# Weight hi/lo split divided between the scalar and GpSimd engines, with separate high and low semaphores and a reshaped output-projection loop

A Trainium2 kernel in raw Bass, reviewed for correctness before it was run.

## The reference

~~~python
import math
import jax, jax.numpy as jnp
from jax import lax
import numpy as np
D_MODEL = 1024
BATCH = 1
SEQ = 1024
DEPTH = 1
M_HEADS = 4
M_QK_DIM = 128
M_V_DIM = 256
M_QK = M_HEADS * M_QK_DIM
M_WIDTH = M_HEADS * M_V_DIM
M_CHUNK = 64
CONV_WIDTH = 4
A_HEADS = 8
A_HEAD_DIM = 64
A_V_DIM = 2 * A_HEAD_DIM
A_QK = A_HEADS * 2 * A_HEAD_DIM
A_WIDTH = A_HEADS * A_V_DIM
Q_BLOCK = 128
ROPE_THETA = 500000.0
ROPE_DIMS = A_HEAD_DIM // 4
EPS = 1e-6
SPLIT_SIZES = (2 * M_QK, M_WIDTH, 4 * M_HEADS, M_WIDTH, M_WIDTH, A_QK, A_QK, A_WIDTH, A_WIDTH, 2 * D_MODEL)
IN_COLS = sum(SPLIT_SIZES)
kernel_name = "hybrid_mlstm_diffattn_gated_block"
def _rmsnorm(x, g):
    xf = x.astype(jnp.float32)
    y = xf * lax.rsqrt(jnp.mean(xf * xf, axis=-1, keepdims=True) + EPS)
    return (y * g.astype(jnp.float32)).astype(x.dtype)
def _rope_partial(x):
    S = x.shape[-2]
    half = ROPE_DIMS // 2
    inv = ROPE_THETA ** (-jnp.arange(0, ROPE_DIMS, 2, dtype=jnp.float32) / ROPE_DIMS)
    ang = jnp.arange(S, dtype=jnp.float32)[:, None] * inv[None, :]
    cos, sin = jnp.cos(ang), jnp.sin(ang)
    xf = x.astype(jnp.float32)
    x1, x2, rest = xf[..., :half], xf[..., half:ROPE_DIMS], xf[..., ROPE_DIMS:]
    out = jnp.concatenate([x1 * cos - x2 * sin, x2 * cos + x1 * sin, rest], axis=-1)
    return out.astype(x.dtype)
def _centred_dwconv(x, w, b):
    C = x.shape[-1]
    left = CONV_WIDTH // 2
    y = lax.conv_general_dilated(x, w[:, None, :].astype(x.dtype), window_strides=(1,),
                                 padding=[(left, CONV_WIDTH - 1 - left)],
                                 dimension_numbers=('NWC', 'WIO', 'NWC'), feature_group_count=C)
    return y + b.astype(x.dtype)
def _mlstm_chunkwise(q, k, v, i_pre, log_f):
    N, H, S, dk = q.shape
    dv = v.shape[-1]
    L = M_CHUNK
    nc = S // L
    f32 = jnp.float32
    q = q.astype(f32) * (dk ** -0.5)
    def chunk(t):
        return jnp.moveaxis(t.astype(f32).reshape(t.shape[:2] + (nc, L) + t.shape[3:]), 2, 0)
    qc, kc, vc, ic = chunk(q), chunk(k), chunk(v), chunk(i_pre)
    ac = jnp.cumsum(chunk(log_f), axis=-1)
    causal = jnp.tril(jnp.ones((L, L), dtype=bool))
    def body(carry, xs):
        C, n, m = carry
        qb, kb, vb, ib, ab = xs
        D = ab[..., :, None] - ab[..., None, :] + ib[..., None, :]
        D = jnp.where(causal, D, -jnp.inf)
        inter = ab + m[..., None]
        mj = jnp.maximum(inter, jnp.max(D, axis=-1))
        w_inter = jnp.exp(inter - mj)
        s = jnp.einsum('nhjd,nhsd->nhjs', qb, kb) * jnp.exp(D - mj[..., None])
        num = w_inter[..., None] * jnp.einsum('nhjd,nhde->nhje', qb, C) + jnp.einsum('nhjs,nhse->nhje', s, vb)
        den = w_inter * jnp.einsum('nhjd,nhd->nhj', qb, n) + jnp.sum(s, axis=-1)
        h = num / jnp.maximum(jnp.abs(den), jnp.exp(-mj))[..., None]
        A = ab[..., -1]
        g = A[..., None] - ab + ib
        m_new = jnp.maximum(A + m, jnp.max(g, axis=-1))
        wk = jnp.exp(g - m_new[..., None])
        decay = jnp.exp(A + m - m_new)
        C_new = decay[..., None, None] * C + jnp.einsum('nhs,nhsd,nhse->nhde', wk, kb, vb)
        n_new = decay[..., None] * n + jnp.einsum('nhs,nhsd->nhd', wk, kb)
        return (C_new, n_new, m_new), h
    init = (jnp.zeros((N, H, dk, dv), f32), jnp.zeros((N, H, dk), f32), jnp.zeros((N, H), f32))
    _, hs = lax.scan(body, init, (qc, kc, vc, ic, ac))
    return jnp.moveaxis(hs, 0, 2).reshape(N, H, S, dv)
def _diff_attention(q, k, v, lam):
    B, H, _, S, dh = q.shape
    nb = S // Q_BLOCK
    scale = dh ** -0.5
    qb = jnp.moveaxis(q.reshape(B, H, 2, nb, Q_BLOCK, dh), 3, 0)
    def block(qblk):
        s = jnp.einsum('bhcqd,bhckd->bhcqk', qblk, k).astype(jnp.float32) * scale
        p = jax.nn.softmax(s, axis=-1)
        a = p[:, :, 0] - lam * p[:, :, 1]
        return jnp.einsum('bhqk,bhke->bhqe', a, v.astype(jnp.float32))
    out = lax.map(block, qb)
    return jnp.moveaxis(out, 0, 2).reshape(B, H, S, 2 * dh).astype(v.dtype)
def _layer(x, layer_idx, pre_g, w_in, conv_w, conv_b, gate_b, m_norm_g, lambda_qk, a_norm_g,
           w_branch_m, w_branch_a, b_merge, w_out, post_g):
    B, S, _ = x.shape
    xn = _rmsnorm(x, pre_g)
    proj = xn @ w_in
    cuts = [int(c) for c in np.cumsum(SPLIT_SIZES)[:-1]]
    m_qk, m_v, m_g, m_o, m_z, a_q, a_k, a_v, a_z, g_merge = jnp.split(proj, cuts, axis=-1)
    m_qk = jax.nn.silu(_centred_dwconv(m_qk, conv_w, conv_b))
    mq, mk = jnp.split(m_qk, 2, axis=-1)
    mq = mq.reshape(B, S, M_HEADS, M_QK_DIM).transpose(0, 2, 1, 3)
    mk = mk.reshape(B, S, M_HEADS, M_QK_DIM).transpose(0, 2, 1, 3)
    mv = m_v.reshape(B, S, M_HEADS, M_V_DIM).transpose(0, 2, 1, 3)
    gates = (m_g.reshape(B, S, 4, M_HEADS) + gate_b).astype(jnp.float32).transpose(2, 0, 3, 1)
    i_fw, f_fw, i_bw, f_bw = gates[0], gates[1], gates[2], gates[3]
    q2 = jnp.concatenate([mq, jnp.flip(mq, 2)], axis=0)
    k2 = jnp.concatenate([mk, jnp.flip(mk, 2)], axis=0)
    v2 = jnp.concatenate([mv, jnp.flip(mv, 2)], axis=0)
    i2 = jnp.concatenate([i_fw, jnp.flip(i_bw, -1)], axis=0)
    lf2 = jax.nn.log_sigmoid(jnp.concatenate([f_fw, jnp.flip(f_bw, -1)], axis=0))
    h2 = _mlstm_chunkwise(q2, k2, v2, i2, lf2)
    h = h2[:B] + jnp.flip(h2[B:], 2)
    h = _rmsnorm(h.transpose(0, 2, 1, 3), m_norm_g.reshape(M_HEADS, M_V_DIM)).astype(x.dtype)
    h_a = jax.nn.sigmoid(m_o) * h.reshape(B, S, M_WIDTH) * jax.nn.silu(m_z)
    aq = _rope_partial(a_q.reshape(B, S, A_HEADS, 2, A_HEAD_DIM).transpose(0, 2, 3, 1, 4))
    ak = _rope_partial(a_k.reshape(B, S, A_HEADS, 2, A_HEAD_DIM).transpose(0, 2, 3, 1, 4))
    av = a_v.reshape(B, S, A_HEADS, A_V_DIM).transpose(0, 2, 1, 3)
    lam_init = 0.8 - 0.6 * math.exp(-0.3 * layer_idx)
    lq = lambda_qk.astype(jnp.float32)
    lam = jnp.exp(jnp.sum(lq[0] * lq[1])) - jnp.exp(jnp.sum(lq[2] * lq[3])) + lam_init
    o = _diff_attention(aq, ak, av, lam)
    o = _rmsnorm(o, a_norm_g).astype(jnp.float32) * (1.0 - lam_init)
    o = o.astype(x.dtype).transpose(0, 2, 1, 3).reshape(B, S, A_WIDTH)
    h_b = o * jax.nn.silu(a_z)
    g = jax.nn.sigmoid(g_merge + b_merge)
    g_a, g_b = jnp.split(g, 2, axis=-1)
    y = g_a * (h_a @ w_branch_m) + g_b * (h_b @ w_branch_a)
    out = y @ w_out
    return x + _rmsnorm(out, post_g)
def setup_inputs(seed: int = 0) -> dict:
    key = jax.random.key(seed)
    ks = jax.random.split(key, 16)
    f32 = jnp.float32
    nrm = lambda k, shp, s: (jax.random.normal(k, shp, f32) * s)
    x = nrm(ks[0], (BATCH, SEQ, D_MODEL), 1.0)
    pre_norm_g = 1.0 + nrm(ks[1], (DEPTH, D_MODEL), 0.02)
    w_in = nrm(ks[2], (DEPTH, D_MODEL, IN_COLS), D_MODEL ** -0.5)
    conv_w = nrm(ks[3], (DEPTH, CONV_WIDTH, 2 * M_QK), CONV_WIDTH ** -0.5)
    conv_b = nrm(ks[4], (DEPTH, 2 * M_QK), 0.02)
    f_base = jnp.linspace(3.0, 6.0, M_HEADS, dtype=f32)
    zero = jnp.zeros((M_HEADS,), f32)
    gate_base = jnp.stack([zero, f_base, zero, f_base])[None]
    gate_b = gate_base + nrm(ks[5], (DEPTH, 4, M_HEADS), 0.1)
    m_norm_g = 1.0 + nrm(ks[6], (DEPTH, M_WIDTH), 0.02)
    lambda_qk = nrm(ks[7], (DEPTH, 4, A_HEAD_DIM), 0.1)
    a_norm_g = 1.0 + nrm(ks[8], (DEPTH, A_V_DIM), 0.02)
    w_branch_m = nrm(ks[9], (DEPTH, M_WIDTH, D_MODEL), M_WIDTH ** -0.5)
    w_branch_a = nrm(ks[10], (DEPTH, A_WIDTH, D_MODEL), A_WIDTH ** -0.5)
    b_merge = nrm(ks[11], (DEPTH, 2 * D_MODEL), 0.02)
    w_out = nrm(ks[12], (DEPTH, D_MODEL, D_MODEL), D_MODEL ** -0.5)
    post_norm_g = 1.0 + nrm(ks[13], (DEPTH, D_MODEL), 0.02)
    return {"x": x, "pre_norm_g": pre_norm_g, "w_in": w_in, "conv_w": conv_w, "conv_b": conv_b,
            "gate_b": gate_b, "m_norm_g": m_norm_g, "lambda_qk": lambda_qk, "a_norm_g": a_norm_g,
            "w_branch_m": w_branch_m, "w_branch_a": w_branch_a, "b_merge": b_merge, "w_out": w_out,
            "post_norm_g": post_norm_g}
def reference(x, pre_norm_g, w_in, conv_w, conv_b, gate_b, m_norm_g, lambda_qk, a_norm_g,
              w_branch_m, w_branch_a, b_merge, w_out, post_norm_g):
    for l in range(DEPTH):
        x = _layer(x, l, pre_norm_g[l], w_in[l], conv_w[l], conv_b[l], gate_b[l], m_norm_g[l],
                   lambda_qk[l], a_norm_g[l], w_branch_m[l], w_branch_a[l], b_merge[l], w_out[l],
                   post_norm_g[l])
    return x
_drawn_inputs = setup_inputs
def setup_inputs(seed=0):
    import zlib
    import numpy as np
    out = dict(_drawn_inputs(seed))
    spreads = {}
    factors = {'conv_b': 7.969, 'm_norm_g': 7.125, 'a_norm_g': 4.69, 'b_merge': 8.0, 'post_norm_g': 3.88}
    for name, (base, spread) in spreads.items():
        noise = np.random.default_rng([zlib.crc32(name.encode()), seed]).standard_normal(out[name].shape)
        drawn = base * np.exp(spread * noise) if base else spread * noise
        out[name] = __import__('jax').numpy.asarray(drawn.astype(out[name].dtype))
    for name, factor in factors.items():
        out[name] = (out[name] * factor).astype(out[name].dtype)
    return out
~~~

## The kernel before

This version passed the check below.

Parts that the change does not touch are left out, as marked.

~~~python
import math
from contextlib import ExitStack
import numpy as np
import concourse.bass as bass
from concourse import mybir
P = 128
D = 1024
S = 1024
KT = D // P
ST = S // P
HALF = 512
MH, MQK, MV = 4, 128, 256
NC = S // P
AH, AD, AV = 8, 64, 128
CONV = 4
THETA, ROPE = 500000.0, AD // 4
EPS = 1e-6
LAM_INIT = 0.8 - 0.6 * math.exp(-0.3 * 0)
MASKED = -1e30
SPLITS = (2 * MH * MQK, MH * MV, 4 * MH, MH * MV, MH * MV, 2 * AH * AD, 2 * AH * AD, AH * AV, AH * AV, 2 * D)
C_MQK, C_MV, C_MG, C_MO, C_MZ, C_AQ, C_AK, C_AV, C_AZ, C_GM, IN_COLS = (
    int(c) for c in np.cumsum((0,) + SPLITS))
G_M = 8
G_A = G_M + 8 * MH
G_GL = G_A + 4 * (AH - 1)
G_G = G_GL + 4
G_FA = G_G + 8
G_FB = G_FA + KT
G_O = G_FB + KT
G_END = G_O + KT
F32 = mybir.dt.float32
F32R = mybir.dt.float32r
ALU = mybir.AluOpType
ACT = mybir.ActivationFunctionType
AX_X = mybir.AxisListType.X
PASSES = ((0, 0), (0, 1), (1, 0))
SPLIT_K = 2
K_ID, K_REV, K_MASK, K_COS, K_SIN = 0, P, 2 * P, 4 * P, 4 * P + S
K_END = 4 * P + 2 * S
Q_M, Q_B, Q_WINTER, Q_EMJ, Q_WK = range(5)
ROWS = 32 + MH
V_CW, V_CB, V_MG = 0, CONV * 2 * MH, (CONV + 1) * 2 * MH
V_BM, V_AG, V_ROWS = V_MG + KT, V_MG + 3 * KT, V_MG + 3 * KT + 1
PREP_DVE = ("wg_zero", "wg_hi", "wg_lo", "ident_r", "mask_r", "vecs", "conv0", "again", "bmerge", "pick",
# ... lines 45 to 47 left out
PREP_ACT = ("lam_exp", "exp_f", "ln_f", "decay", "w_inter", "emj", "w_k")
N_SMALL = 13
# ... lines 50 to 57 left out
V_ROUND = (0, 3)
# ... lines 59 to 63 left out
def hybrid_block(nc, x, pre_norm_g, w_in, conv_w, conv_b, gate_b, m_norm_g, lambda_qk, a_norm_g,
                 w_branch_m, w_branch_a, b_merge, w_out, post_norm_g, consts, out):
    ctx = ExitStack()
    with ctx:
        def sb(name, shape, dt=F32, at=ctx):
            return at.enter_context(nc.sbuf_tensor(name, shape, dt))
        def sem(name):
            return ctx.enter_context(nc.semaphore(name))
        def signal(name, per_head=1, base=0):
            return Signal(sem(name), per_head, base)
        spill_m = nc.dram_tensor("spill_m", [2, KT, P, S], F32, kind="Internal").ap()
        spill_a = nc.dram_tensor("spill_a", [2, KT, P, S], F32, kind="Internal").ap()
        spill_g = nc.dram_tensor("spill_g", [2 * KT, P, S], F32, kind="Internal").ap()
# ... lines 77 to 191 left out
        o_scope.close()
        ys, orow = hT, ya
        outT = [qkf[:, 0], qkf[:, 1]]
        post_bc, junk_row = fw, fb
        ps = ctx.enter_context(nc.psum_tensor("ps", [P, 8, HALF], F32))
        x_loaded = [sem(f"x_loaded{i}") for i in range(4)]
        first_loaded = sem("first_loaded")
        small_loaded = sem("small_loaded")
        rope_loaded = sem("rope_loaded")
        raw_loaded = [sem(f"raw_loaded{i}") for i in range(2)]
        spilled_m = [sem(f"spilled_m{i}") for i in range(2)]
        spilled_a = sem("spilled_a")
        h_loaded = [sem("h_m_loaded"), sem("h_a_loaded")]
        g_spilled = [sem(f"g_spilled{i}") for i in range(2)]
        g_loaded = [sem(f"g_loaded{i}") for i in range(2)]
        res_loaded = sem("res_loaded")
        stored = sem("stored")
        step_begun = sem("step_begun")
        w_split = sem("w_split")
        proj_done = sem("proj_done")
        proj_read = sem("proj_read")
        consts_set = sem("consts_set")
        x_stat = sem("x_stat")
        x_scaled = sem("x_scaled")
        x_tr = sem("x_transposed")
        x_hi = sem("x_hi")
        x_lo = sem("x_lo")
        prep_pe = sem("prep_pe")
        prep_dve = sem("prep_dve")
        prep_act = sem("prep_act")
        pads_set = sem("pads_set")
        hcols = signal("hcols", 4)
        score_done = signal("score_done", 8)
        diag_done = signal("diag_done", 8)
        w_done = signal("w_done", 8)
        ptf_done = signal("ptf_done", 8)
        pthi_done = signal("pthi_done", 8)
# ... lines 229 to 283 left out
        y_hi = sem("y_hi")
        y_lo = sem("y_lo")
        post_loaded = sem("post_loaded")
        o_tr = sem("o_tr")
        o_squares = sem("o_squares")
        o_sums = sem("o_sums")
        o_rows = sem("o_rows")
        o_stat = sem("o_stat")
        o_out = sem("o_out")
        block = ctx.enter_context(nc.Block())
        def tile_no(base, per_head, h, j):
            return per_head * h + (base + j), (base + j) % 2
        @block.sync
        def _(sp):
            def load_weights(base, per_head, h, j, src, col0):
                assert per_head % 2 == 0
                g, b = tile_no(base, per_head, h, j)
                if not (isinstance(g, int) and g < 2):
                    sp.wait_ge(w_split, 2 * g - 2)
                    if not isinstance(g, int):
                        sp.sem_inc(step_begun, 1)
                sp.dma_start(raw[b][:], src[:, :, bass.ds(col0, P)]).then_inc(raw_loaded[b], 16)
            for t in range(4):
                sp.dma_start(xin[t], x_v[t]).then_inc(x_loaded[t], 16)
                if t == 0:
                    sp.dma_start(ident[:], consts[:, K_ID:K_ID + P]).then_inc(first_loaded, 16)
                    sp.dma_start(pre_bc[:], pre_norm_g[0].partition_broadcast(P)).then_inc(first_loaded, 16)
            small = [
                (wg[:], w_in_v[:, :, C_MG:C_MG + 16]),
                (vrows[V_CW:V_CB, :], conv_w[0].rearrange("w (j p) -> (w j) p", p=P)),
                (vrows[V_CB:V_MG, :], conv_b[0].rearrange("(j p) -> j p", p=P)),
                (vrows[V_MG:V_BM, :], m_norm_g[0].rearrange("(j p) -> j p", p=P)),
                (vrows[V_BM:V_AG, :], b_merge[0].rearrange("(j p) -> j p", p=P)),
                (vrows[V_AG:V_ROWS, :], a_norm_g),
                *((gbias[64 * kind + 32 * r:64 * kind + 32 * r + MH, :],
                   gate_b[0, 2 * r + kind:2 * r + kind + 1, :].rearrange("g h -> h g"))
                  for r in range(2) for kind in range(2)),
# ... lines 321 to 324 left out
            for dst, src in small:
                sp.dma_start(dst, src, allow_slow_non_contiguous=True).then_inc(small_loaded, 16)
            assert len(small) == N_SMALL
            for j in range(2):
# ... lines 329 to 338 left out
            def m_head(h, last):
# ... lines 340 to 347 left out
                else:
                    for j, c in enumerate((C_AQ, C_AK, C_AV, C_AZ)):
                        load_weights(G_M, 8, h, 4 + j, w_in_v, c)
            with sp.Fori(0, MH - 1) as h:
                m_head(h, False)
            m_head(MH - 1, True)
            def store_a(h, n):
                sp.wait_ge(a_olo.sem, a_olo.after(h, n))
                sp.dma_start(spill_a[:, bass.ds(h, 1), :, 2 * n * P:2 * (n + 1) * P].rearrange(
                    "i one p s -> p i (one s)"), osp[:].bitcast(F32)).then_inc(spilled_a, 16)
            def double_keys(hh):
                own = (slice(0, AD), slice(AD, P))
                for c in range(2):
                    sp.wait_ge(a_qk_lo.sem, a_qk_lo.after(hh, c))
                    sp.dma_start(ks[own[1 - c], c].bitcast(F32), ks[own[c], c].bitcast(F32)).then_inc(k_doubled, 16)
            def a_tiles(h, first):
                for j, c in enumerate((C_AQ, C_AK, C_AV, C_AZ)):
# ... lines 365 to 367 left out
                    if not first:
                        store_a(h - 1, j)
            a_tiles(0, True)
            with sp.Fori(1, AH - 1) as h:
                a_tiles(h, False)
            for i in range(4):
                load_weights(G_GL, 0, 0, i, w_in_v, C_GM + (4 + i) * P)
# ... lines 375 to 389 left out
            for j in range(2):
                load_h(0, j)
            with sp.Fori(1, 4) as c:
                for j in range(2):
                    load_weights(G_G, 2, c, j, w_in_v, C_GM + (8 + j) * P + 2 * P * c)
# ... lines 395 to 398 left out
            def branch(n, base, weights, first):
                with sp.Fori(first, KT // 2) as c:
                    for j in range(2):
                        load_weights(base, 2, c, j, weights, 2 * P * c + j * P)
# ... lines 403 to 415 left out
            for j in range(2):
                load_weights(G_O, 0, 0, j, wo_v, j * P)
            sp.wait_ge(proj_done, 2 * G_O)
            def load_residual(t):
                sp.dma_start(xres[:, bass.ds(t, 1)].rearrange("p one d -> p (one d)"),
                             x_v[bass.ds(t, 1)].rearrange("one p d -> (one p) d")).then_inc(res_loaded, 16)
            for j in range(2):
                load_residual(j)
            sp.wait_ge(f_y, KT)
            sp.dma_start(post_bc[:], post_norm_g[0].partition_broadcast(P)).then_inc(post_loaded, 16)
            with sp.Fori(1, KT // 2) as c:
                for j in range(2):
                    load_weights(G_O, 2, c, j, wo_v, c * 2 * P + j * P)
                    load_residual(2 * c + j)
            for t in range(ST):
                sp.wait_ge(o_out, t + 1)
                sp.dma_start(out_v[t], orow[:, t]).then_inc(stored, 16)
            sp.wait_ge(stored, 16 * ST)
        @block.gpsimd
        def _(pool):
            def split_weights(base, per_head, h, j):
                g, b = tile_no(base, per_head, h, j)
                pool.wait_ge(raw_loaded[b], 16 * ((per_head // 2) * h + ((base + j) // 2 + 1)))
                if not (isinstance(g, int) and g < 2):
                    pool.wait_ge(proj_done, 2 * g - 2)
                for k in range(0, KT, SPLIT_K):
                    ks_ = slice(k, k + SPLIT_K)
                    hi = pool.tensor_tensor(wsp[b][:, 0, ks_], raw[b][:, ks_],
                                            ones[:, 0:1].unsqueeze(2).to_broadcast([P, SPLIT_K, P]), ALU.mult)
                hi.then_inc(w_split, 1)
                pool.wait_ge(w_split, 2 * g + 1)
                for k in range(0, KT, SPLIT_K):
                    ks_ = slice(k, k + SPLIT_K)
                    lo = pool.tensor_tensor(wsp[b][:, 1, ks_], raw[b][:, ks_], wsp[b][:, 0, ks_].bitcast(F32),
                                            ALU.subtract)
                lo.then_inc(w_split, 1)
            def rope(hh, n):
                for half in range(2):
                    cols = slice(half * HALF, (half + 1) * HALF)
                    turn = 4 * hh + (n + half)
                    pool.wait_ge(shuf_done, turn + 1)
                    own, other = qkf[:, n // 2, cols], (rawa, rawb)[n // 2][:, cols]
                    pool.tensor_tensor(own, own, cos[:, cols], ALU.mult).then_inc(rope_done, 1)
                    pool.tensor_tensor(other, other, sin[:, cols], ALU.mult).then_inc(rope_done, 1)
                    pool.wait_ge(rope_done, 3 * turn + 2)
                    pool.tensor_tensor(own, own, other, ALU.add).then_inc(rope_done, 1)
            def with_rope(base, per_head, h, j, hh):
                split_weights(base, per_head, h, j)
                split_weights(base, per_head, h, j + 1)
                split_weights(base, per_head, h, j + 2)
                rope(hh, 0)
                split_weights(base, per_head, h, j + 3)
                rope(hh, 2)
            pool.wait_ge(consts_set, 2)
            for j in range(G_M):
                split_weights(0, 0, 0, j)
            pool.wait_ge(rope_loaded, 16 * 2)
            with pool.Fori(0, MH - 1) as h:
                for j in range(8):
                    split_weights(G_M, 8, h, j)
            for j in range(4):
                split_weights(G_M, 8, MH - 1, j)
            for j in range(4, 8):
                split_weights(G_M, 8, MH - 1, j)
            rope(0, 0)
            pool.wait_ge(rope_done, 3 * 1 + 3)
            pool.sem_inc(rope_done, 6)
            with pool.Fori(0, AH - 1) as h:
                with_rope(G_A, 4, h, 0, h + 1)
            with pool.Fori(0, (G_END - G_GL) // 2) as c:
                for j in range(2):
                    split_weights(G_GL, 2, c, j)
        @block.tensor
        def _(pe):
            def proj_half(base, per_head, h, j, half, moving=xs, amid=None, amid_at=KT // 2, begin=0, end=KT):
                g, b = tile_no(base, per_head, h, j)
                if half == 0 and begin == 0:
                    pe.wait_ge(w_split, 2 * g + 2)
                if begin == 0 and not is_zero(g):
                    pe.wait_ge(proj_read, 2 * g + half - 1)
                cols = slice(half * HALF, (half + 1) * HALF)
                for k in range(begin, end):
                    if amid is not None and k == amid_at:
                        amid()
                    for n, (wl, xl) in enumerate(PASSES):
                        mm = pe.matmul(ps[:, half, :], wsp[b][:, wl, k, :], moving[:, xl, k, cols],
                                       start=(k == 0 and n == 0), stop=(k == KT - 1 and n == 2))
                if end == KT:
                    mm.then_inc(proj_done, 1)
            def product(dst, st, mv, start=True, stop=True):
                for n, (a, b) in enumerate(PASSES):
                    mm = pe.matmul(dst, st(a), mv(b), start=(start and n == 0), stop=(stop and n == 2))
                return mm
            def product_exact(dst, st, mv_one):
                for a in range(2):
                    mm = pe.matmul(dst, st(a), mv_one, start=(a == 0), stop=(a == 1))
# ... lines 512 to 527 left out
            for half in range(2):
                for k in range(KT):
                    for n, (wl, xl) in enumerate(PASSES):
                        mm = pe.matmul(ps[:, 6 + half, :], wgs[:, wl, k, :],
                                       xs[:, xl, k, half * HALF:(half + 1) * HALF],
                                       start=(k == 0 and n == 0), stop=(k == KT - 1 and n == 2))
            mm.then_inc(prep_pe, 1)
            for j in range(6):
# ... lines 536 to 538 left out
            for m in range(MH):
                for r in range(2):
                    at = 256 + 2 * NC * m + NC * r
                    mm = pe.matmul(ps[:, 7, at:at + NC], pick[:, r, m, :], r_dec[:], start=True, stop=True)
            mm.then_inc(prep_pe, 1)
            pe.wait_ge(prep_act, prep_act_at("w_k"))
# ... lines 545 to 552 left out
            pe.matmul(ps[:, 7, 0:NC * 5 * MH], rev[:], colrev[:].rearrange("p c q m -> p (c q m)"),
                      start=True, stop=True).then_inc(prep_pe, 1)
            def tr_round(h, k, srcs, first=False):
                bank = (7, 2)[k % 2]
                if not first:
# ... lines 558 to 561 left out
            def k_rounds(h):
                pe.wait_ge(conv_dve.sem, conv_dve.after(h + 1, 13))
                for i in range(2):
                    tr_round(h, 6 + i, [qkf[:, 1, c * P:(c + 1) * P] for c in range(4 * i, 4 * i + 4)])
            def v_rounds(h, e, first=False):
                g, _ = tile_no(G_M, 8, h, 6 + e)
                pe.wait_ge(proj_read, 2 * g + 2)
# ... lines 569 to 572 left out
            def m_scores(h, t):
# ... lines 574 to 583 left out
                pe.matmul(ps[:, 2, 2 * P:4 * P], ones[:], dg[:].rearrange("p r j -> p (r j)"),
                          start=False, stop=True).then_inc(score_done.sem, 1)
            def m_products(h, t):
                if t > 0:
# ... lines 588 to 638 left out
            def a_scores(h, q):
# ... lines 640 to 642 left out
                for c in range(2):
# ... lines 644 to 651 left out
                    mm.then_inc(a_score.sem, 1)
            def a_round(h, k, srcs, first=False):
                if not first:
                    pe.wait_ge(a_tr_read.sem, a_tr_read.after(h, k) - 1)
# ... lines 656 to 672 left out
            def squares(h, n):
                pe.wait_ge(a_osq.sem, a_osq.after(h, n))
                pe.matmul(ps[:, 7, 2 * P:4 * P], ones[:], osq[:], start=True, stop=True).then_inc(a_ss.sem, 1)
            def a_head(h, first, last):
                def filler(n, amid=None, begin=0, end=KT):
# ... lines 678 to 726 left out
            def out_rows(c, par):
                for i in range(2):
                    pe.wait_ge(proj_read, 2 * (G_O + c) + i + 1)
                    if not is_zero(c):
                        pe.wait_ge(o_squares, 2 * c + i - 1)
# ... lines 732 to 752 left out
        def _(dve):
# ... lines 754 to 758 left out
            dve.memset(eps[:], EPS).then_inc(consts_set, 1)
            dve.memset(ones[:], 1.0).then_inc(consts_set, 1)
            dve.memset(rawa[:], 0.0).then_inc(consts_set, 1)
            dve.memset(r_reset[:], 1.0).then_inc(consts_set, 1)
# ... lines 763 to 766 left out
            dve.wait_ge(consts_set, 4)
            dve.tensor_copy(ones_r[:], ones[:, 0:2]).then_inc(consts_set, 1)
            starts = r_reset[:].rearrange("m (c j) -> m c j", j=P)[:, :, 0]
            dve.memset(starts, 0.0).then_inc(consts_set, 1)
# ... lines 771 to 949 left out
            def m_step(h, t):
# ... lines 951 to 959 left out
                if t < NC - 1:
                    dve.wait_ge(kwhi_done.sem, kwhi_done.after(h, t))
                    for r in range(2):
                        lo = dve.scalar_tensor_tensor(kw[:, 1, r], kseq[:, chunk(r, t)], hc[:, 8 * r + t, Q_WK:Q_WK + 1],
                                                      kw[:, 0, r].bitcast(F32), ALU.mult, ALU.subtract)
                    lo.then_inc(kwlo_done.sem, 1)
                if t == 1:
                    clear_pads()
# ... lines 968 to 1124 left out
            def maxima(h, q):
                for c in range(2):
                    dve.wait_ge(a_score.sem, a_score.after(h, 2 * q + c))
                    dve.tensor_reduce(nmax[:, q % 2, c:c + 1], ps[:, 2 + 2 * c:4 + 2 * c, :].rearrange("p b k -> p (b k)"),
                                      AX_X, ALU.max, negate=True).then_inc(a_max.sem, 1)
            def a_low_round(h, k, dst):
                dve.wait_ge(a_tr_hi.sem, a_tr_hi.after(h, k))
# ... lines 1132 to 1150 left out
            def a_head(h, first, last):
# ... lines 1152 to 1157 left out
                for q in range(ST):
# ... lines 1159 to 1185 left out
                    if q == 7:
                        o_out_gate(h, 2)
                        o_out_low(h, 2)
                    if not last and q in (1, 3):
                        shuffle(h + 1, q - 1)
                    if q == 1:
# ... lines 1192 to 1194 left out
                    if q % 2 == 1:
                        o_square(h, q // 2)
            a_head(0, True, False)
            with dve.Fori(1, AH - 1) as h:
                a_head(h, False, False)
            a_head(AH - 1, False, True)
            o_out_gate(AH - 1, 3)
            o_out_low(AH - 1, 3)
            def merge(n, base):
                with dve.Fori(0, KT // 2) as c:
                    for par in range(2):
                        i = KT * n + 2 * c + par
# ... lines 1207 to 1211 left out
                        dve.scalar_tensor_tensor(fw[:], z, 0.0, fw[:], ALU.min, ALU.subtract).then_inc(f_logsig, 1)
                        g, _ = tile_no(base, 2, c, par)
                        dve.wait_ge(proj_read, 2 * g + 2)
                        dve.wait_ge(f_act, 3 * i + 3)
# ... lines 1216 to 1232 left out
            def rows(c, par):
                for i in range(2):
                    dve.wait_ge(o_tr, 2 * c + i + 1)
                    dst = orow[:, 4 * i:4 * i + 4, bass.ds(c * P, P)]
                    gain = post_bc[:, bass.ds(c * P, P)].unsqueeze(1).to_broadcast([P, 4, P])
                    dve.tensor_tensor(dst, ps[:, 2 + 2 * par + i, :].rearrange("p (t s) -> p t s", t=4), gain,
                                      ALU.mult).then_inc(o_rows, 1)
                dve.wait_ge(o_squares, 2 * c + 2)
                dve.wait_ge(o_sums, c + 1)
                dve.tensor_tensor(row_sums[:], row_sums[:], tile_sums[:, par], ALU.add).then_inc(o_sums, 1)
            with dve.Fori(0, KT // 2) as c2:
                for par in range(2):
                    rows(2 * c2 + par, par)
            dve.wait_ge(res_loaded, 16 * ST)
            dve.wait_ge(o_stat, 2)
            dve.wait_ge(o_rows, 2 * KT)
            for t in range(ST):
                dve.scalar_tensor_tensor(orow[:, t], orow[:, t], tail_stat[:, t:t + 1], xres[:, t],
                                         ALU.mult, ALU.add).then_inc(o_out, 1)
        @block.scalar
        def _(act):
            def mark(ins, name):
                assert name in PREP_ACT
                ins.then_inc(prep_act, 1)
            def read_half(base, per_head, h, j, half, dst, scale=1.0, bias=None):
                g, _ = tile_no(base, per_head, h, j)
                act.wait_ge(proj_done, 2 * g + half + 1)
                if bias is None:
                    act.activation(dst, ps[:, half, :], ACT.Copy, scale=scale).then_inc(proj_read, 1)
                else:
                    act.activation(dst, ps[:, half, :], ACT.Identity, bias=bias).then_inc(proj_read, 1)
            def exp_ln(t, sig, waits_own):
                act.activation(t, t, ACT.Exp).then_inc(sig, 1)
                act.wait_ge(sig, waits_own)
                act.activation(t, t, ACT.Ln, bias=1.0).then_inc(sig, 1)
            act.preload_act_table_set("natural_log_exp_and_others")
            for i in range(2):
                act.sem_inc(spilled_m[i], 16)
            act.sem_inc(spilled_a, 16)
            def x_high(t):
                for i in range(2):
                    act.wait_ge(x_tr, 2 * t + i + 1)
                    act.activation(xs[:, 0, 4 * i:4 * i + 4, t * P:(t + 1) * P],
                                   ps[:, 2 + 2 * (t % 2) + i, :].rearrange("p (k s) -> p k s", k=4),
                                   ACT.Copy).then_inc(x_hi, 1)
            act.wait_ge(consts_set, 1)
            for t in range(ST):
                act.wait_ge(x_loaded[t % 4], 16 * (t // 4 + 1))
                act.activation(rawb[:], xin[t % 4], ACT.Square, accum_out=xstat[:, 0, t:t + 1]).then_inc(x_stat, 1)
                act.wait_ge(x_stat, 3 * t + 1)
# ... lines 1283 to 1295 left out
            def qk_high(hn, j):
                act.wait_ge(conv_dve.sem, conv_dve.after(hn, 12 + j))
                act.activation((qT, kT)[j][:, 0], qkf[:, j], ACT.Copy).then_inc(qk_hi.sem, 1)
            def read_conv(base, per_head, h, hn, j, tile):
                for half in range(2):
# ... lines 1301 to 1304 left out
            def k_rows(h):
                for i in range(2):
                    act.wait_ge(tr_done.sem, tr_done.after(h, 6 + i))
                    act.activation(kseq[:, 4 * i:4 * i + 4], ps[:, (7, 2)[i], :].rearrange("p (c d) -> p c d", c=4),
                                   ACT.Copy).then_inc(tr_read.sem, 1)
            def v_high(h, e):
                for i in range(2):
                    act.wait_ge(tr_done.sem, tr_done.after(h, 4 + 4 * e + i))
                    act.activation(vS[:, 0, 4 * i:4 * i + 4, e * P:(e + 1) * P],
                                   ps[:, (7, 2)[i], :].rearrange("p (c d) -> p c d", c=4),
                                   ACT.Copy).then_inc(tr_hi.sem, 1)
            def read_gate(base, per_head, h, j, half, n, buf, bias):
                if half == 0 and not (isinstance(n, int) and n < 2):
                    act.wait_ge(g_spilled[j % 2], 16 * ((KT + 4) // 2 - 2 + h if not isinstance(n, int) else n // 2))
                read_half(base, per_head, h, j, half, buf[:, j % 2, half * HALF:(half + 1) * HALF], bias=bias)
                if half == 1:
                    g, _ = tile_no(base, per_head, h, j)
                    act.wait_ge(proj_read, 2 * g + 2)
                    act.dma_start(spill_g[bass.ds(n, 1)].rearrange("one p s -> (one p) s"), buf[:, j % 2]) \
# ... lines 1324 to 1386 left out
            def m_step(h, t, last):
# ... lines 1388 to 1397 left out
                if t > 0:
                    act.wait_ge(intra_done.sem, intra_done.after(h, t - 1))
                act.activation(pt[:, 0], ptf[:], ACT.Copy).then_inc(pthi_done.sem, 1)
                if t < NC - 1:
                    if t > 0:
# ... lines 1403 to 1428 left out
                if t < NC - 1:
                    act.wait_ge(state_done.sem, state_done.after(h, t))
                    act.activation(cs[:, 0], cf[:], ACT.Copy).then_inc(chi_done.sem, 1)
            own = (slice(0, AD), slice(AD, P))
            def k_high(hh):
# ... lines 1434 to 1437 left out
                for c in range(2):
                    act.activation(ks[own[c], c, 0], qkf[own[c], 1], ACT.Copy).then_inc(a_qk_hi.sem, 1)
            def q_high(hh, comps=(0, 1)):
                for c in comps:
                    act.activation(qs[own[c], c], qkf[own[c], 0], ACT.Copy).then_inc(a_qk_hi.sem, 1)
            def read_rope(base, per_head, h, hh, n, half):
                if half == 0 and not is_zero(hh):
# ... lines 1445 to 1447 left out
            def m_head(h, last):
# ... lines 1449 to 1467 left out
                for e in range(2):
                    for k in (2 * e, 2 * e + 1):
                        i = k % 2
                        act.wait_ge(tr_read.sem, tr_read.after(h, k))
                        act.wait_ge(spilled_m[i], 16 * (2 * h + (e + 1)))
                        act.activation(hsp[i][:, 0], hst[:], ACT.Copy).then_inc(hsp_hi.sem, 1)
                        if k == 2 and not last:
                            conv_exp_ln(h + 1, 1)
# ... lines 1476 to 1513 left out
            def high_round(h, k, dst):
                act.wait_ge(a_tr.sem, a_tr.after(h, k))
                act.activation(dst, ps[:, 6, :].rearrange("p (k s) -> p k s", k=4), ACT.Copy).then_inc(a_tr_hi.sem, 1)
            def at_dst(q, i):
                return at_s[:, 0, 4 * i:4 * i + 4, (q % 2) * P:(q % 2 + 1) * P]
            def o_read(h, n):
                act.wait_ge(a_pv.sem, a_pv.after(h, n))
                if n > 0:
                    act.wait_ge(a_ost.sem, a_ost.after(h, 2 * (n - 1)))
                act.activation(of[:], ps[:, 7, 0:2 * P], ACT.Copy).then_inc(a_of.sem, 1)
            def o_rstd(h, n):
                act.wait_ge(a_ss.sem, a_ss.after(h, n))
# ... lines 1526 to 1530 left out
            def o_high(h, n):
                act.wait_ge(a_ost.sem, a_ost.after(h, 2 * n + 1))
                act.wait_ge(spilled_a, 16 * (4 * h + (n + 1)))
                act.activation(osp[:, 0], ost[:], ACT.Copy).then_inc(a_ohi.sem, 1)
            def a_head(h, first, last):
                def read_filler(n):
# ... lines 1537 to 1557 left out
                for q in range(ST):
                    if q % 2 == 0 and q > 0:
                        act.wait_ge(a_pv.sem, a_pv.after(h, q // 2 - 1))
                    high_round(h, round_of(q, 0), at_dst(q, 0))
# ... lines 1562 to 1565 left out
                    high_round(h, round_of(q, 1), at_dst(q, 1))
                    if q == 7 and not last:
                        q_high(h + 1, (1,))
                    if q + 1 < ST:
                        exps(h, q + 1, (1,))
                    if q == 0:
                        high_round(h, V_ROUND[1], va[:, 0, 4:8, :])
                    if q % 2 == 0 and q > 0:
                        o_rstd(h, q // 2 - 1)
                    if not last and q == 6:
                        act.wait_ge(a_score.sem, a_score.after(h, 15))
                        k_high(h + 1)
                    if q < 5:
                        read_filler(q + 1)
                    elif q > 5:
                        read_filler(q)
                    if q == 0 and not first:
                        o_high(h - 1, 3)
                    if q == 1:
# ... lines 1585 to 1592 left out
            for i in range(2):
                act.wait_ge(spilled_m[i], 16 + 16 * 2 * MH)
            a_head(0, True, False)
            with act.Fori(1, AH - 1) as h:
                a_head(h, False, False)
            a_head(AH - 1, False, True)
            o_rstd(AH - 1, 3)
            o_high(AH - 1, 3)
            with act.Fori(0, 4) as c:
                for j in range(2):
                    act.activation(fbias[:, j:j + 1], bmerge[:, bass.ds(8 + j + 2 * c, 1)], ACT.Copy).then_inc(bias_set, 1)
                    act.wait_ge(bias_set, 2 * c + (j + 1))
                    for half in range(2):
                        read_gate(G_G, 2, c, j, half, 8 + j + 2 * c, qkf, fbias[:, j:j + 1])
            def merge(n, base):
                with act.Fori(0, KT // 2) as c:
                    for par in range(2):
                        i = KT * n + 2 * c + par
                        act.wait_ge(f_product, i + 1)
                        read_half(base, 2, c, par, 0, fb[:, 0:HALF])
                        act.wait_ge(f_abs, i + 1)
                        act.activation(fw[:], fw[:], ACT.Exp).then_inc(f_act, 1)
                        act.wait_ge(f_act, 3 * i + 1)
                        act.activation(fw[:], fw[:], ACT.Ln, bias=1.0).then_inc(f_act, 1)
                        act.wait_ge(f_logsig, i + 1)
                        act.activation(fw[:], fw[:], ACT.Exp).then_inc(f_act, 1)
                        read_half(base, 2, c, par, 1, fb[:, HALF:2 * HALF])
                        if n == 1:
                            act.wait_ge(f_y, 2 * c + par + 1)
                            act.sem_inc(step_begun, 1)
                            act.activation(ys[:, 0, bass.ds(2 * c + par, 1), :].rearrange("p one s -> p (one s)"),
                                           ya[:, bass.ds(2 * c + par, 1), :].rearrange("p one s -> p (one s)"),
                                           ACT.Copy).then_inc(y_hi, 1)
            merge(0, G_FA)
            merge(1, G_FB)
            def out_tile(c, par):
                if not (isinstance(c, int) and c < 2):
                    act.wait_ge(o_tr, 2 * c - 2)
                for half in range(2):
                    act.wait_ge(proj_done, 2 * (G_O + c) + half + 1)
                    act.activation(outT[par][:, half * HALF:(half + 1) * HALF], ps[:, half, :],
                                   ACT.Copy).then_inc(proj_read, 1)
            def row_squares(c, par):
                if not (isinstance(c, int) and c < 2):
                    act.wait_ge(o_sums, c)
                for i in range(2):
                    act.wait_ge(o_rows, 2 * c + i + 1)
                    for q in range(4):
                        t = 4 * i + q
                        a = act.activation(junk_row[:, t * P:(t + 1) * P], ps[:, 2 + 2 * par + i, q * P:(q + 1) * P],
                                           ACT.Square, accum_out=tile_sums[:, par, t:t + 1])
                    a.then_inc(o_squares, 1)
            out_tile(0, 0)
            out_tile(1, 1)
            row_squares(0, 0)
            with act.Fori(1, KT // 2) as c2:
                out_tile(2 * c2, 0)
                row_squares(2 * c2 - 1, 1)
                out_tile(2 * c2 + 1, 1)
                row_squares(2 * c2, 0)
            row_squares(KT - 1, 1)
            act.wait_ge(o_sums, KT + 1)
            act.activation(tail_stat[:], row_sums[:], ACT.Ln, bias=eps[:], scale=1.0 / D).then_inc(o_stat, 1)
            act.wait_ge(o_stat, 1)
            act.activation(tail_stat[:], tail_stat[:], ACT.Exp, scale=-0.5).then_inc(o_stat, 1)
_INS = ["x", "pre_norm_g", "w_in", "conv_w", "conv_b", "gate_b", "m_norm_g", "lambda_qk", "a_norm_g",
        "w_branch_m", "w_branch_a", "b_merge", "w_out", "post_norm_g"]
def constants():
    c = np.zeros((P, K_END), np.float32)
    i = np.arange(P)
    c[:, K_ID:K_ID + P] = i[:, None] == i[None, :]
    c[:, K_REV:K_REV + P] = i[:, None] + i[None, :] == P - 1
    c[:, K_MASK:K_MASK + P] = np.where(i[:, None] > i[None, :], MASKED, 0.0)
    c[:, K_MASK + P:K_MASK + 2 * P] = np.where(i[:, None] < i[None, :], MASKED, 0.0)
    inv = np.float32(THETA) ** (-np.arange(0, ROPE, 2, dtype=np.float32) / np.float32(ROPE))
    ang = (np.arange(S, dtype=np.float32)[None, :] * inv[:, None].astype(np.float32)).astype(np.float32)
    c[:, K_COS:K_COS + S] = 1.0
    half = ROPE // 2
    for first in (0, AD):
        for part, sign in ((0, -1.0), (1, 1.0)):
            rows = slice(first + part * half, first + (part + 1) * half)
            c[rows, K_COS:K_COS + S] = np.cos(ang)
            c[rows, K_SIN:K_SIN + S] = sign * np.sin(ang)
    return c
def kernel(**inputs):
    import concourse.bacc as bacc
    from concourse.bass_utils import run_bass_kernel_spmd
    nc = bacc.Bacc("TRN2", target_bir_lowering=False, num_devices=1)
    arrays = {f"in_{n}": np.ascontiguousarray(inputs[n]) for n in _INS}
    arrays["consts"] = constants()
    args = [nc.dram_tensor(n, a.shape, mybir.dt.from_np(a.dtype), kind="ExternalInput").ap()
            for n, a in arrays.items()]
    out = nc.dram_tensor("out", (1, S, D), F32, kind="ExternalOutput").ap()
# ... lines 1686 to 1689 left out
~~~

## The change

The change takes the rounding copy that makes the high half of each weight tile off the GpSimd engine and gives it to the scalar engine. The scalar engine does it right after reading the second half of the projection two tiles earlier. GpSimd keeps the subtraction that makes the low half, and still does both halves of the first two tiles, which have no earlier projection to follow. `w_split` becomes `w_high` and `w_low`, so the loader and the tensor engine wait on one count per tile. The last two output tiles are peeled because no weights remain to be split.

~~~diff
--- before.py
+++ after.py
@@ -206,9 +206,10 @@
         g_loaded = [sem(f"g_loaded{i}") for i in range(2)]
         res_loaded = sem("res_loaded")
         stored = sem("stored")
         step_begun = sem("step_begun")
-        w_split = sem("w_split")
+        w_high = sem("w_high")
+        w_low = sem("w_low")
         proj_done = sem("proj_done")
         proj_read = sem("proj_read")
         consts_set = sem("consts_set")
         x_stat = sem("x_stat")
@@ -298,9 +299,9 @@
             def load_weights(base, per_head, h, j, src, col0):
                 assert per_head % 2 == 0
                 g, b = tile_no(base, per_head, h, j)
                 if not (isinstance(g, int) and g < 2):
-                    sp.wait_ge(w_split, 2 * g - 2)
+                    sp.wait_ge(w_low, g - 1)
                     if not isinstance(g, int):
                         sp.sem_inc(step_begun, 1)
                 sp.dma_start(raw[b][:], src[:, :, bass.ds(col0, P)]).then_inc(raw_loaded[b], 16)
             for t in range(4):
@@ -434,22 +435,23 @@
         @block.gpsimd
         def _(pool):
             def split_weights(base, per_head, h, j):
                 g, b = tile_no(base, per_head, h, j)
-                pool.wait_ge(raw_loaded[b], 16 * ((per_head // 2) * h + ((base + j) // 2 + 1)))
-                if not (isinstance(g, int) and g < 2):
+                if isinstance(g, int) and g < 2:
+                    pool.wait_ge(raw_loaded[b], 16)
+                    for k in range(0, KT, SPLIT_K):
+                        ks_ = slice(k, k + SPLIT_K)
+                        hi = pool.tensor_tensor(wsp[b][:, 0, ks_], raw[b][:, ks_],
+                                                ones[:, 0:1].unsqueeze(2).to_broadcast([P, SPLIT_K, P]), ALU.mult)
+                    hi.then_inc(w_high, 1)
+                else:
                     pool.wait_ge(proj_done, 2 * g - 2)
-                for k in range(0, KT, SPLIT_K):
-                    ks_ = slice(k, k + SPLIT_K)
-                    hi = pool.tensor_tensor(wsp[b][:, 0, ks_], raw[b][:, ks_],
-                                            ones[:, 0:1].unsqueeze(2).to_broadcast([P, SPLIT_K, P]), ALU.mult)
-                hi.then_inc(w_split, 1)
-                pool.wait_ge(w_split, 2 * g + 1)
+                pool.wait_ge(w_high, g + 1)
                 for k in range(0, KT, SPLIT_K):
                     ks_ = slice(k, k + SPLIT_K)
                     lo = pool.tensor_tensor(wsp[b][:, 1, ks_], raw[b][:, ks_], wsp[b][:, 0, ks_].bitcast(F32),
                                             ALU.subtract)
-                lo.then_inc(w_split, 1)
+                lo.then_inc(w_low, 1)
             def rope(hh, n):
                 for half in range(2):
                     cols = slice(half * HALF, (half + 1) * HALF)
                     turn = 4 * hh + (n + half)
@@ -489,9 +491,9 @@
         def _(pe):
             def proj_half(base, per_head, h, j, half, moving=xs, amid=None, amid_at=KT // 2, begin=0, end=KT):
                 g, b = tile_no(base, per_head, h, j)
                 if half == 0 and begin == 0:
-                    pe.wait_ge(w_split, 2 * g + 2)
+                    pe.wait_ge(w_low, g + 1)
                 if begin == 0 and not is_zero(g):
                     pe.wait_ge(proj_read, 2 * g + half - 1)
                 cols = slice(half * HALF, (half + 1) * HALF)
                 for k in range(begin, end):
@@ -1253,15 +1255,21 @@
         def _(act):
             def mark(ins, name):
                 assert name in PREP_ACT
                 ins.then_inc(prep_act, 1)
+            def split_high(base, per_head, h, j):
+                _, b = tile_no(base, per_head, h, j)
+                act.wait_ge(raw_loaded[b], 16 * ((per_head // 2) * h + ((base + j) // 2 + 1)))
+                act.activation(wsp[b][:, 0], raw[b][:], ACT.Copy).then_inc(w_high, 1)
             def read_half(base, per_head, h, j, half, dst, scale=1.0, bias=None):
                 g, _ = tile_no(base, per_head, h, j)
                 act.wait_ge(proj_done, 2 * g + half + 1)
                 if bias is None:
                     act.activation(dst, ps[:, half, :], ACT.Copy, scale=scale).then_inc(proj_read, 1)
                 else:
                     act.activation(dst, ps[:, half, :], ACT.Identity, bias=bias).then_inc(proj_read, 1)
+                if half == 1:
+                    split_high(base, per_head, h, j + 2)
             def exp_ln(t, sig, waits_own):
                 act.activation(t, t, ACT.Exp).then_inc(sig, 1)
                 act.wait_ge(sig, waits_own)
                 act.activation(t, t, ACT.Ln, bias=1.0).then_inc(sig, 1)
@@ -1624,15 +1632,17 @@
                                            ya[:, bass.ds(2 * c + par, 1), :].rearrange("p one s -> p (one s)"),
                                            ACT.Copy).then_inc(y_hi, 1)
             merge(0, G_FA)
             merge(1, G_FB)
-            def out_tile(c, par):
+            def out_tile(c, par, more=True):
                 if not (isinstance(c, int) and c < 2):
                     act.wait_ge(o_tr, 2 * c - 2)
                 for half in range(2):
                     act.wait_ge(proj_done, 2 * (G_O + c) + half + 1)
                     act.activation(outT[par][:, half * HALF:(half + 1) * HALF], ps[:, half, :],
                                    ACT.Copy).then_inc(proj_read, 1)
+                if more:
+                    split_high(G_O, 2, c // 2 if isinstance(c, int) else c2, 2 + par)
             def row_squares(c, par):
                 if not (isinstance(c, int) and c < 2):
                     act.wait_ge(o_sums, c)
                 for i in range(2):
@@ -1644,13 +1654,16 @@
                     a.then_inc(o_squares, 1)
             out_tile(0, 0)
             out_tile(1, 1)
             row_squares(0, 0)
-            with act.Fori(1, KT // 2) as c2:
+            with act.Fori(1, KT // 2 - 1) as c2:
                 out_tile(2 * c2, 0)
                 row_squares(2 * c2 - 1, 1)
                 out_tile(2 * c2 + 1, 1)
                 row_squares(2 * c2, 0)
+            for c in (KT - 2, KT - 1):
+                out_tile(c, c % 2, more=False)
+                row_squares(c - 1, (c - 1) % 2)
             row_squares(KT - 1, 1)
             act.wait_ge(o_sums, KT + 1)
             act.activation(tail_stat[:], row_sums[:], ACT.Ln, bias=eps[:], scale=1.0 / D).then_inc(o_stat, 1)
             act.wait_ge(o_stat, 1)
~~~

## The check

The check is the build for the chip, then a run in the instruction-level simulator with its race detector on. The run must end, and the outputs must be finite and agree with the reference within bounds. The ways it can end:

A. it passes
B. a data race: two accesses to the same memory (SBUF, PSUM or DRAM) that nothing orders, a PSUM bank conflict among them
C. a semaphore race: a wait that different increments can meet, or an increment or clear that is not ordered with a wait and can change what the wait sees
D. deadlock or hang: instructions wait on each other for ever, whether the build finds the cycle, the simulator stops, or the run times out
E. NaN or inf turns up in an output or on the way
F. wrong values: finite, but they differ from the reference by more than the check allows
G. a read of memory that was never written or still holds another tile's data, or an access out of bounds
H. the build refuses the kernel: no space, an operand or instruction that the hardware rules do not allow, or a check of the builder such as low-precision accumulation
I. the chip stops the program with an error

## The review, before the run

**Tile numbering.** `split_high(base, per_head, h, j + 2)` names tile g+2 with the same parity. Its wait is 16·(g'//2+1), where g' is that tile, because every base and every per_head is even. In the output stage, `out_tile` 0 and 1 split 98 and 99. Trips c2=1,2 split 2·c2+98 and 2·c2+99, which are 100 to 103. Tiles 6 and 7 pass `more=False`. The peeled order is out 6, squares 5, out 7, squares 6, squares 7, as before. Safe.

**wsp[b], high half.** ACT overwrites it for g+2 after `act.wait_ge(proj_done, 2 * g + half + 1)` with half=1, so PE has finished tile g. Pool's low pass over tile g comes earlier through `w_low`. Safe.

**wsp[b], low half.** Pool waits `proj_done, 2 * g - 2`, then `w_high, g + 1`. Safe for g≥2.

**raw[b].** The reload of tile g waits `w_low, g - 1`, so the low pass of g-2 is done. That pass followed the high pass through `w_high`. Pool no longer waits on `raw_loaded` for g≥2, but ACT's increment carries that order.

**Operands and numerics.** A Copy from fp32 into the fp32r split buffer has the same form as `x_high`. The low half subtracts whatever was stored, so a rounding difference is absorbed. There are 1024 elements per partition, and Copy needs no other activation table.

**Deadlock.** ACT now blocks on the load of g+2 just after reading g, two tiles earlier than the data was needed before. SP must therefore not put a store that needs later ACT work ahead of that load.
- In attention, `split_high` for (h+1,0) falls at q=4 of head h. Its load follows `store_a(h-1,3)`, whose `o_high` is at q=0.
- The load of (h+1,1) is needed at q=7 and follows `store_a(h,0)`. The `o_high` for that store is not shown, but should fall well before q=7.
- The first two G_G loads lie in omitted lines. They must precede the last head's final stores. The visible G_O code loads weights first, which makes that likely.

**w_high, the place of least trust.** This semaphore has two writers: Pool for tiles 0 and 1, ACT from tile 2 on. Pool's order is hi(0), wait 1, lo(0), hi(1), wait 2, lo(1). ACT's first increment is for tile 2 and needs two things:
- `proj_done` ≥ 2, which rests on PE's `w_low, g + 1` = 1, that is lo(0);
- `raw_loaded[0]` ≥ 32, whose DMA rests on SP's `w_low, g - 1` = 1, again lo(0).

Neither chain contains hi(1). The visible x preparation and gate projection do not depend on Pool's tile 1 either. After lo(0), Pool's second increment and ACT's first are therefore concurrent.

Pool's wait for 2 is the one guarding lo(1) against hi(1). It can be met by hi(0)+hi(1), or by hi(0)+ACT's tile 2. In the second case lo(1) may read `wsp[1][:, 0]` before hi(1) has landed.

By time the second case is remote, since a DMA and a whole projection lie between, so values should be right in the run. Nothing formal excludes it, though: the Trainium skill's "Trainium Architecture — The Big Picture" says engines synchronise only through semaphores. The old `w_split` had Pool as its only writer, so the count was unambiguous.

From tile 2 on, the wait for 3 needs all of hi(0), hi(1) and ACT's first, and ACT alone increments afterwards. The ambiguity is confined to tile 1. A separate semaphore for Pool's two high passes, or an ACT wait for `w_low` ≥ 2 before its first increment, would close it.

The pass case rests on the detector crediting PE's late wait with lo(1) because `w_low` already stood at 2 by then.

Chances: A 30, B 5, C 50, D 11, E 0.5, F 1.5, G 0.5, H 1, I 0.5.

Forecast: C.

## The result

The version failed with a semaphore race.

~~~text
SemaphoreRace: Activation (I-7621) increments semaphore 121:w_high from 2 to 3 and is not ordered after Pool (I-598)'s wait for it >= 2, which can be met by Pool (I-596) (incremented it to 2) and also by this update: on hardware the wait may pass after either.
~~~

## The repair

A later version passed the same check. Against the failing version:

~~~diff
--- before.py
+++ after.py
@@ -201,18 +201,19 @@
         raw_loaded = [sem(f"raw_loaded{i}") for i in range(2)]
         spilled_m = [sem(f"spilled_m{i}") for i in range(2)]
         spilled_a = sem("spilled_a")
         h_loaded = [sem("h_m_loaded"), sem("h_a_loaded")]
         g_spilled = [sem(f"g_spilled{i}") for i in range(2)]
         g_loaded = [sem(f"g_loaded{i}") for i in range(2)]
         res_loaded = sem("res_loaded")
         stored = sem("stored")
         step_begun = sem("step_begun")
+        w_first = sem("w_first")
         w_high = sem("w_high")
         w_low = sem("w_low")
         proj_done = sem("proj_done")
         proj_read = sem("proj_read")
         consts_set = sem("consts_set")
         x_stat = sem("x_stat")
         x_scaled = sem("x_scaled")
         x_tr = sem("x_transposed")
         x_hi = sem("x_hi")
@@ -436,22 +437,23 @@
         def _(pool):
             def split_weights(base, per_head, h, j):
                 g, b = tile_no(base, per_head, h, j)
                 if isinstance(g, int) and g < 2:
                     pool.wait_ge(raw_loaded[b], 16)
                     for k in range(0, KT, SPLIT_K):
                         ks_ = slice(k, k + SPLIT_K)
                         hi = pool.tensor_tensor(wsp[b][:, 0, ks_], raw[b][:, ks_],
                                                 ones[:, 0:1].unsqueeze(2).to_broadcast([P, SPLIT_K, P]), ALU.mult)
-                    hi.then_inc(w_high, 1)
+                    hi.then_inc(w_first, 1)
+                    pool.wait_ge(w_first, g + 1)
                 else:
                     pool.wait_ge(proj_done, 2 * g - 2)
-                pool.wait_ge(w_high, g + 1)
+                    pool.wait_ge(w_high, g - 1)
                 for k in range(0, KT, SPLIT_K):
                     ks_ = slice(k, k + SPLIT_K)
                     lo = pool.tensor_tensor(wsp[b][:, 1, ks_], raw[b][:, ks_], wsp[b][:, 0, ks_].bitcast(F32),
                                             ALU.subtract)
                 lo.then_inc(w_low, 1)
             def rope(hh, n):
                 for half in range(2):
                     cols = slice(half * HALF, (half + 1) * HALF)
                     turn = 4 * hh + (n + half)
~~~

## Which parts matter

Each of these was run through the same check:

- only the part of the repair at lines 210 to 210 (from `w_high = sem("w_high")`) of the failing version: failed with a semaphore race, as before

## Why

**The fault.** The semaphore `w_high` has two writers. Pool increments it for tiles 0 and 1 with `hi.then_inc(w_high, 1)`. ACT increments it from tile 2 on, at the end of `act.activation(wsp[b][:, 0], raw[b][:], ACT.Copy).then_inc(w_high, 1)`. Pool waits on the same count for every tile with `pool.wait_ge(w_high, g + 1)`.

**Counting it out.** Pool runs hi(0), wait ≥ 1, lo(0), hi(1), wait ≥ 2, lo(1). The second high pass takes the count from 1 to 2, and the wait for g=1 asks for 2. These are the increment and the wait that the message gives to Pool. Pool makes only two increments, so "from 2 to 3" is ACT's first, for tile 2.

ACT's first increment rests on two waits:
- `proj_done` ≥ 2, the second half of tile 0. PE starts that tile at `pe.wait_ge(w_low, g + 1)` = 1, which lo(0) meets.
- `raw_loaded[0]` ≥ 32, the second load into `raw[0]`. SP issues it after `sp.wait_ge(w_low, g - 1)` = 1, which is again lo(0).

Both chains leave Pool at lo(0), before hi(1) and before the wait for 2. Nothing therefore puts ACT's increment after that wait. The count of 2 can be hi(0) plus hi(1), or hi(0) plus ACT's tile 2. Lines left out could have added an order, but the tool reports none.

The other waits are sound. The wait for 1 comes before lo(0) in Pool's order, so ACT's increment follows it. The wait for 3 cannot be met without hi(1): ACT's second increment needs tile 1 projected, hence `w_low` ≥ 2, hence lo(1).

The old `w_split` was incremented by Pool alone. The change broke that by moving most of the high passes to another engine while the count stayed shared.

**The repair.** Pool's two high passes now increment `w_first`, and Pool waits for them with `pool.wait_ge(w_first, g + 1)`. From tile 2 on Pool waits with `pool.wait_ge(w_high, g - 1)`. ACT is then the only writer of `w_high`, and tile g is its (g − 1)th increment, so the threshold falls by the two increments that moved away. Each count now has one writer that increments in program order, so each wait has one meaning. This is a cure: it removes the second way to meet the wait, and adds no wait between engines.

The declaration of `w_first` is needed for the rest to build, but run alone it failed as before. The remedy is in the second hunk. Its three changes (the target of the increment, the new wait, the old wait moved into `else` with `g - 1`) belong together. Keeping `g + 1` on a count that lacks Pool's two would ask for two increments too many; that was not run.

**Not settled.** An ACT wait for `w_low` ≥ 2 before its first `split_high`, with the shared semaphore kept, should also order the increment after the wait; not run. The tool stopped at this race, but the repaired version keeps the ACT-side splits, the `w_low` waits and the peeled output loop, and it passed.

## On a chip

Harm on a chip is possible in principle but unlikely: if the load of `raw[1]` came very late, the wait for 2 could pass on ACT's increment, and lo(1) could be issued before hi(1) had completed. Both passes run in order on Pool over the same partitions, and the Trainium skill's "GPSIMD Engine Reference" says each core takes its share of the next instruction after finishing its own, though it also says that completion, not the push, means the data has landed. This rests on that page and the code; no chip run is shown.

## The review in hindsight

The forecast was right, and so was the place. The deciding step was to follow ACT's first increment back through `proj_done` and `raw_loaded[0]`, find that both chains start at lo(0), and conclude "Neither chain contains hi(1)". That gives the tool's message almost word for word: the value, the two engines and the two ways to meet the wait for 2. The first remedy it named, a separate semaphore for Pool's two high passes, is the repair that passed.

One statement was correct but left without its proof. "From tile 2 on, the wait for 3 needs all of hi(0), hi(1) and ACT's first" also requires that ACT's second increment cannot stand in for hi(1), which follows from tile 1's projection waiting for `w_low` ≥ 2.

The review gave Pool's order, hi(1) ahead of lo(1), but the remark that lo(1) might read `wsp[1][:, 0]` early did not draw on it or say that both passes touch the same partitions, which makes the harm smaller still. The deadlock doubts about ACT blocking on loads were fair given the omitted lines; the repaired version keeps those waits and passed.

## What to carry to other kernels

When part of a job moves to another engine, list the writers of every semaphore that the job increments. For each wait, ask whether a later increment by the second writer can be reached without passing that wait; follow its chain back to the first engine and see where it leaves. Look closely at the hand-over, where the old writer's last counts meet the new writer's first; that is where this race lay. Giving each writer its own semaphore, with thresholds shifted by the counts that moved, removed the ambiguity here.
